# A change to a kernel

A Trainium2 kernel in raw Bass. Each change is traced through the code before it is run; then its result is given, and at the end why.

## The inputs

From the reference program:

~~~python
D_MODEL = 1024
BATCH = 1
SEQ = 2048
DEPTH = 1
DEC_BATCH = 8
DEC_SEQ = 16
PAST_LEN = 128
CHUNK = 64
Q_BLOCK = 128
RMS_EPS = 1e-6
ATTN_WIDTH = D_MODEL // 2
A_HEAD_DIM = 64
A_HEADS = ATTN_WIDTH // (2 * A_HEAD_DIM)
QK_A = A_HEADS * 2 * A_HEAD_DIM
REC_WIDTH = D_MODEL - ATTN_WIDTH
R_HEADS = 4
R_DV = REC_WIDTH // R_HEADS
R_DK = 128
FK_R = R_HEADS * R_DK
SPLITS = list(np.cumsum([QK_A, QK_A, ATTN_WIDTH, FK_R, FK_R, REC_WIDTH])[:].tolist())
IN_COLS = 2 * QK_A + ATTN_WIDTH + 2 * FK_R + 2 * REC_WIDTH
MIX_WIDTH = ATTN_WIDTH + REC_WIDTH
N_GROUPS = 4
EXPERTS_PER_GROUP = 8
N_EXPERTS = N_GROUPS * EXPERTS_PER_GROUP
TOP_K = 2
D_EXPERT = 512
ROW_BLOCK = 128
kernel_name = "hymba_diffattn_hgrn2_hmoe_stream"
F32 = jnp.float32
_drawn_inputs = setup_inputs
def setup_inputs(seed: int = 0) -> dict:
    key = jax.random.key(seed)
    ks = jax.random.split(key, 24)
    nrm = lambda k, s, sc: jax.random.normal(k, s, F32) * sc
    gain = lambda k, s: 1.0 + 0.02 * jax.random.normal(k, s, F32)
    return {
        "x_prompt": nrm(ks[0], (BATCH, SEQ, D_MODEL), 1.0),
        "x_sample": nrm(ks[1], (DEC_BATCH, DEC_SEQ, D_MODEL), 1.0),
        "cache_k": nrm(ks[2], (DEPTH, DEC_BATCH, PAST_LEN, A_HEADS, 2 * A_HEAD_DIM), 1.0),
        "cache_v": nrm(ks[3], (DEPTH, DEC_BATCH, PAST_LEN, A_HEADS, 2 * A_HEAD_DIM), 1.0),
        "state_rec": nrm(ks[4], (DEPTH, DEC_BATCH, R_HEADS, R_DK, R_DV), 0.5),
        "w_in": nrm(ks[5], (DEPTH, D_MODEL, IN_COLS), D_MODEL ** -0.5),
        "lam_q1": nrm(ks[6], (DEPTH, A_HEAD_DIM), 0.1),
        "lam_k1": nrm(ks[7], (DEPTH, A_HEAD_DIM), 0.1),
        "lam_q2": nrm(ks[8], (DEPTH, A_HEAD_DIM), 0.1),
        "lam_k2": nrm(ks[9], (DEPTH, A_HEAD_DIM), 0.1),
        "subln_w": gain(ks[10], (DEPTH, 2 * A_HEAD_DIM)),
        "lb_param": nrm(ks[11], (DEPTH + 1, FK_R), 0.5),
        "gnorm_w": gain(ks[12], (DEPTH, R_DV)),
        "w_out": nrm(ks[13], (DEPTH, MIX_WIDTH, D_MODEL), MIX_WIDTH ** -0.5),
        "norm1_w": gain(ks[14], (DEPTH, D_MODEL)),
        "norm2_w": gain(ks[15], (DEPTH, D_MODEL)),
        "w_group": nrm(ks[16], (DEPTH, D_MODEL, N_GROUPS), D_MODEL ** -0.5),
        "w_router": nrm(ks[17], (DEPTH, D_MODEL, N_EXPERTS), D_MODEL ** -0.5),
        "w_e_gate": nrm(ks[18], (DEPTH, N_EXPERTS, D_MODEL, D_EXPERT), D_MODEL ** -0.5),
        "w_e_up": nrm(ks[19], (DEPTH, N_EXPERTS, D_MODEL, D_EXPERT), D_MODEL ** -0.5),
        "w_e_down": nrm(ks[20], (DEPTH, N_EXPERTS, D_EXPERT, D_MODEL), D_EXPERT ** -0.5),
        "final_w": gain(ks[21], (D_MODEL,)),
    }
def setup_inputs(seed=0):
    import zlib
    import numpy as np
    out = dict(_drawn_inputs(seed))
    spreads = {}
    factors = {'lam_k2': 6.252,
     'subln_w': 2.707,
     'gnorm_w': 12.038,
     'final_w': 7.493,
     'lam_q1': 3.599,
     'norm2_w': 4.285}
    for name, (base, spread) in spreads.items():
        noise = np.random.default_rng([zlib.crc32(name.encode()), seed]).standard_normal(out[name].shape)
        drawn = base * np.exp(spread * noise) if base else spread * noise
        out[name] = __import__('jax').numpy.asarray(drawn.astype(out[name].dtype))
    for name, factor in factors.items():
        out[name] = (out[name] * factor).astype(out[name].dtype)
    return out
~~~

## The kernel

This version passes the check below. Parts that the changes do not touch are left out, as marked.

~~~python
from contextlib import ExitStack
import concourse.bass as bass
from concourse import mybir
P = 128
D = 1024
DC = D // P
SEQ = 2048
NT = SEQ // P
TILES = NT + 1
HEADS = 4
HW = 512
EPS = 1e-6
N_GRP = 4
N_EXP = 32
LOGITS = N_GRP + N_EXP
D_EXP = 512
QUEUE = TILES * P
PAD_ROWS = P // 2
N_BLOCKS = 2 * TILES + N_EXP - 1
# ... lines 20 to 24 left out
I32 = mybir.dt.int32
# ... lines 26 to 30 left out
AX = mybir.AxisListType
# ... lines 32 to 35 left out
class Chain:
    def __init__(self, eng, sem):
        self.eng, self.sem, self.base, self.n = eng, sem, 0, 0
    def loop(self, i, per_iter):
        self.start, self.n = self.base + self.n, 0
        self.base = i * per_iter + self.start
# ... lines 42 to 44 left out
        self.base, self.n = self.start + trips * self.per_iter, 0
    def after(self, ins):
        ins.then_inc(self.sem, 1)
        self.n += 1
        self.eng.wait_ge(self.sem, self.base + self.n)
# ... lines 50 to 54 left out
    def sem(name):
        held.append(nc.alloc_semaphore(name))
        return held[-1]
# ... lines 58 to 61 left out
def wait(eng, sem, value):
    if not isinstance(value, int) or value > 0:
        eng.wait_ge(sem, value)
# ... lines 65 to 73 left out
def project(nc, dr, consts):
    ident = consts["ident"]
    with ExitStack() as ctx:
        sb = lambda n, s, d=F32: ctx.enter_context(nc.sbuf_tensor(n, s, d))
        ps = lambda n, s, d=F32: ctx.enter_context(nc.psum_tensor(n, s, d))
        sem = stage_semaphores(nc, ctx)
# ... lines 80 to 99 left out
        gate = sb("gate", [P, HW])
        gnrow = sb("gnorm_row", [P, P])
        diff = sb("level_decay", [P, 2, HW])
        X = sb("level_operand", [P, 2, HW])
# ... lines 104 to 120 left out
        lps = [ps(f"level_psum{s}", [P, HW]) for s in range(2)]
# ... lines 122 to 153 left out
        def _(sp):
# ... lines 155 to 159 left out
            sp.dma_start(n1[:, :], dr["norm1_w"].to_broadcast([P, D])).then_inc(row_in, 16)
# ... lines 161 to 209 left out
        def _(pool):
# ... lines 211 to 226 left out
            pool.affine_select(out=rowmask[:, :], in_=rowmask[:, :], compare_op=ALU.is_ge, fill=0.0, base=DEC - 1,
                               pattern=[[DEC, DEC_B]], channel_multiplier=-1).then_inc(masks_ok, 1)
# ... lines 229 to 251 left out
        def _(act):
            chain = Chain(act, act_step)
            act.sem_inc(z_act, 1)
            act.wait_ge(row_in, 64)
            act.wait_ge(consts["sem"], consts["n"])
# ... lines 257 to 290 left out
            def expg(t, u):
                act.wait_ge(z_dve, 4 * t + 5)
                wait(act, orow_ok, t)
                nc.scalar.activation(gate[:, :], gr[:, u, :], ACT.Exp, scale=-1.0).then_inc(eg_ok, 1)
# ... lines 295 to 351 left out
        def _(dve):
            chain = Chain(dve, dve_step)
            dve.sem_inc(z_dve, 1)
            tt, ts, stt = nc.vector.tensor_tensor, nc.vector.tensor_scalar, nc.vector.scalar_tensor_tensor
            dve.wait_ge(row_in, 64)
            dve.wait_ge(consts["sem"], consts["n"])
# ... lines 358 to 361 left out
            tt(oml[:, :], lbp[:, 1, :], lbp[:, 0, :], ALU.subtract).then_inc(lb_e, 1)
# ... lines 363 to 367 left out
            dve.sem_inc(s_ok, 1)
            def make_h(t):
                dve.wait_ge(rstd_ok, t + 1)
                wait(dve, hT_ps, t)
                stt(out=h[:, :], in0=x[:, :], scalar=st[:, 2:3], in1=n1[:, :], op0=ALU.mult, op1=ALU.mult).then_inc(h_ok, 1)
# ... lines 373 to 381 left out
            def forget(t, u):
# ... lines 383 to 389 left out
                ts(k[:, u, :], F[:, :], -1.0, 1.0, ALU.mult, ALU.add).then_inc(f_ok, 1)
            def silu_q(t, u):
# ... lines 392 to 394 left out
                tt(q[:, u, :], qraw[:, :], eq[:, :], ALU.mult).then_inc(qk_ok, 1)
            def scan(t, u):
# ... lines 397 to 399 left out
                nc.vector.tensor_tensor_scan(bcum[:, u, :], reset[:, :], F[:, :], 0.0, ALU.mult, ALU.add).then_inc(b_ok, 1)
            def decayed(t, u):
# ... lines 402 to 407 left out
                tt(kd[:, :], k[:, u, :], dl[:, :], ALU.mult).then_inc(qek_ok, 1)
            def operand(t, u, pos, m):
# ... lines 410 to 416 left out
                tt(v(X[:, s, :])[:, :, 1, :], v(q[:, u, :])[:, :, 1, :], v(diff[:, s, :])[:, :, 1, :], ALU.mult).then_inc(X_ok, 1)
            def merge(t, pos, m):
                dve.wait_ge(lv_ps, 8 * t + pos + 1)
                dve.sem_inc(merge_turn, 1)
# ... lines 421 to 611 left out
            pe.wait_ge(consts["sem"], consts["n"])
# ... lines 613 to 635 left out
def attend(nc, dr, consts):
    ident = consts["ident"]
# ... lines 638 to 646 left out
    def each_head(eng, step, chain=None, per_head=0):
# ... lines 648 to 658 left out
    with ExitStack() as ctx:
        sb = lambda n, s, d=F32: ctx.enter_context(nc.sbuf_tensor(n, s, d))
        ps = lambda n, s, d=F32: ctx.enter_context(nc.psum_tensor(n, s, d))
        sem = stage_semaphores(nc, ctx)
# ... lines 663 to 679 left out
        q_in, k_in, v_in = ([sem(f"att_{n}_loaded{g}") for g in range(4)] for n in "qkv")
# ... lines 681 to 687 left out
        fac_ok, w1_ok, stand = sem("factors_ready"), sem("second_map_weighed"), sem("p2_pool_stand")
# ... lines 689 to 691 left out
        def _(sp):
# ... lines 693 to 700 left out
            with sp.Fori(0, HEADS) as h:
                for i in range(NT):
                    sp.wait_ge(o_ok, h * NT + i + 1)
                    sp.dma_start(att[i][:, bass.ds(h * P, P)], o[:, i % 2, :]).then_inc(att_out[i % 2], 16)
                    sp.wait_ge(att_out[i % 2], (h * (NT // 2) + i // 2) * 16 + 16)
                    sp.sem_inc(o_free, 1)
        @block.gpsimd
        def _(pool):
            with pool.Fori(0, HEADS) as h:
                for i in range(NT):
                    pool.wait_ge(fac_ok, h * NT + i + 1)
                    for s in range(NSEG[i]):
                        k0, kw = seg_of(i)[s]
                        p1 = pr[:, i % 4, 1, k0 * P:(k0 + kw) * P]
                        pool.sem_inc(stand, 1)
                        pool.tensor_scalar(p1, p1, fac[:, i % 2, 1, s:s + 1], 1.0, ALU.mult, ALU.mult).then_inc(w1_ok, 1)
        @block.scalar
        def _(act):
            act.sem_inc(e_ok, 2)
            act.sem_inc(wt_sb, 2)
# ... lines 721 to 757 left out
        def _(dve):
            chain = Chain(dve, dve_step)
            tt, ts, stt = nc.vector.tensor_tensor, nc.vector.tensor_scalar, nc.vector.scalar_tensor_tensor
            red = nc.vector.tensor_reduce
            dve.sem_inc(o_free, 2)
            dve.wait_ge(lam_in, 64)
            chain.after(tt(lamv[:, 0:4:2, :], lamv[:, 0:4:2, :], lamv[:, 1:4:2, :], ALU.mult))
            red(lamd[:, 2:4], lamv[:, 0:4:2, :], AX.X, ALU.add).then_inc(lam_e, 1)
# ... lines 766 to 768 left out
            tt(coef[:, 1:2], lamd[:, 1:2], lamd[:, 0:1], ALU.subtract).then_inc(lam_e, 1)
# ... lines 770 to 779 left out
            def seg_max(h, i, s):
# ... lines 781 to 786 left out
                red(nmax[:, i % 2, :, s:s + 1], sp_[:, :, 0:kw * P], AX.X, ALU.max, negate=True).then_inc(m_ok, 1)
            def row_max(h, i):
                dve.wait_ge(m_ok, h * PER_HEAD + BASE[i] + NSEG[i])
                red(tot[:, i % 2, 0:2], nmax[:, i % 2, :, 0:NSEG[i]], AX.X, ALU.min).then_inc(nM_ok, 1)
# ... lines 791 to 801 left out
            def weigh(h, i, s):
# ... lines 803 to 806 left out
                stt(out=pr[:, r, 0, c], in0=pr[:, r, 0, c], scalar=fac[:, b, 0, s:s + 1], in1=pr[:, r, 1, c],
                    op0=ALU.mult, op1=ALU.add).then_inc(w_ok, 1)
# ... lines 809 to 813 left out
            def step(h, i):
                cur = NSEG[i] if i < NT else 0
                h1, i1, mid = tile_before(h, i, 1)
                h3, i3, done = tile_before(h, i, 3)
# ... lines 818 to 837 left out
        def _(pe):
            pe.sem_inc(pv, 2)
# ... lines 840 to 851 left out
            def turn(h, i, s):
# ... lines 853 to 860 left out
                if s == NSEG[i] - 1:
                    pe.wait_ge(tg_ps, n + 1)
                    pe.sem_inc(wt_tile, 1)
# ... lines 864 to 889 left out
def attend_sample(nc, dr, consts):
    ident = consts["ident"]
    scale = 64 ** -0.5
    WIN = P + DEC
    with ExitStack() as ctx:
        sb = lambda n, s, d=F32: ctx.enter_context(nc.sbuf_tensor(n, s, d))
        ps = lambda n, s, d=F32: ctx.enter_context(nc.psum_tensor(n, s, d))
        sem = stage_semaphores(nc, ctx)
# ... lines 898 to 935 left out
        def _(pool):
# ... lines 937 to 941 left out
            pool.affine_select(out=own, in_=own, compare_op=ALU.is_ge, fill=HIDDEN, base=DEC - 1,
                               pattern=[[DEC, DEC_B], [0, DEC]], channel_multiplier=-1).then_inc(hide_ok, 1)
# ... lines 944 to 956 left out
        def _(dve):
            chain = Chain(dve, step)
            tt, ts, stt = nc.vector.tensor_tensor, nc.vector.tensor_scalar, nc.vector.scalar_tensor_tensor
            red = nc.vector.tensor_reduce
            dve.wait_ge(lam_in, 64)
            chain.after(tt(lamv[:, 0:4:2, :], lamv[:, 0:4:2, :], lamv[:, 1:4:2, :], ALU.mult))
            red(lamd[:, 2:4], lamv[:, 0:4:2, :], AX.X, ALU.add).then_inc(lam_e, 1)
# ... lines 964 to 968 left out
            tt(coef[:, 1:2], lamd[:, 1:2], lamd[:, 0:1], ALU.subtract).then_inc(lam_e, 1)
# ... lines 970 to 973 left out
            for h in range(HEADS):
# ... lines 975 to 986 left out
                red(nM[:, :], s_sb[:, :, :], AX.X, ALU.max, negate=True).then_inc(m_ok, 1)
# ... lines 988 to 991 left out
                stt(out=s_sb[:, 0, :], in0=s_sb[:, 0, :], scalar=rz[:, 0:1], in1=s_sb[:, 1, :], op0=ALU.mult,
                    op1=ALU.add).then_inc(w_ok, 1)
# ... lines 994 to 1000 left out
        def _(pe):
            pe.wait_ge(kc_in, 16)
            for h in range(HEADS):
                hc = slice(h * P, (h + 1) * P)
                wait(pe, kT_ok, h)
                for b in range(DEC_B):
                    mm = pe.transpose(kps[:, b // 4, (b % 4) * P:(b % 4 + 1) * P], kc[:, b, hc], ident[:, :])
# ... lines 1008 to 1019 left out
                for b in range(2):
                    mm = pe.transpose(tps[:, b * P:(b + 1) * P], s_sb[:, 0, b * P:(b + 1) * P], ident[:, :])
                mm.then_inc(t_ps, 1)
                pe.wait_ge(t_ok, h + 1)
                pe.wait_ge(vc_in, 16)
                for b in range(DEC_B):
                    pe.matmul(ops[:, hc], ww[:, b * P:(b + 1) * P], vc[:, b, hc], start=(b == 0), stop=False)
                mm = pe.matmul(ops[:, hc], wn[:, :], vn[:, hc], start=False, stop=True)
# ... lines 1028 to 1034 stand in the diff
        ps = lambda n, s, d=F32: ctx.enter_context(nc.psum_tensor(n, s, d))
        sem = stage_semaphores(nc, ctx)
        wo = sb("w_out_sb", [P, DC, D])
        wr = sb("w_router_sb", [P, DC, LOGITS])
        n2 = sb("norm2_row", [P, D])
        sub = sb("subln_row", [P, P])
        m = sb("mix", [P, 2, D])
        x = sb("x_res", [P, 2, D])
        mT = sb("mix_T", [P, 2, DC, P])
        h = sb("h2", [P, 2, D])
        hT = sb("h2_T", [P, DC, P])
        junk = sb("square_out4", [P, D], BF16)
        ast = sb("att_stats", [P, 2, 12])
        st = sb("norm2_stats", [P, 4])
        zero = sb("zero_rows", [PAD_ROWS, D])
        glog = sb("group_logits", [P, 8])
        elog = sb("expert_logits", [P, N_EXP])
        elm = sb("masked_logits", [P, N_EXP])
# ... lines 1053 to 1056 left out
        oh = sb("one_hot", [P, 2, 2, N_EXP])
        both = sb("both_hot", [P, 2, N_EXP])
        place = sb("place", [P, N_EXP])
        hit = sb("hit", [P, 2, N_EXP])
        pos = sb("position", [P, 2])
        posi = sb("position_index", [P, 2, 2], U32)
        cnt = sb("expert_count", [P, N_EXP])
        slot = sb("slot_number", [P, TILES, 2], U32)
        init = sb("table_init", [109, 5, P], U32)
        e_of = sb("expert_row", [P, N_EXP])
        g_of = sb("group_row", [P, N_EXP])
        q_of = sb("queue_start_row", [P, N_EXP])
        tri = sb("earlier_tokens", [P, P])
        ones = sb("ones", [P, P])
        full = sb("entry_there", [P, N_EXP, TILES])
        rank = sb("entry_rank", [P, N_EXP * TILES])
        en_of = sb("entry_number", [P, N_EXP * TILES])
        ee_of = sb("entry_expert", [P, N_EXP, TILES])
        th_of = sb("entry_start", [P, TILES])
# ... lines 1076 to 1081 stand in the diff
        mps = ps("mix_T_psum", [P, 2, HW])
        yps = ps("y_psum", [P, 2, HW])
        hps = ps("h2_T_psum", [P, 2, HW])
        lps = ps("logit_psum", [P, HW])
        rps = ps("rank_psum", [P, 2, N_EXP])
        wo_in, rows_in = sem("w_out_loaded"), sem("stage4_rows_loaded")
# ... lines 1088 to 1097 left out
        stand, pool_stand = sem("dve_stand"), sem("pool_stand")
        blk_in, blk_ok, blk_ps = sem("block_rows_loaded"), sem("block_rows_as_floats"), sem("block_rows_in_psum")
        lst_ok, lst_ps, zero_ok = sem("list_ready"), sem("list_in_psum"), sem("zero_rows_ready")
# ... lines 1101 to 1104 left out
        def steps(eng, step, chain=None, per_step=0, last=NT):
            step(0, 0)
            step(1, 1)
            with eng.Fori(1, last // 2) as i:
# ... lines 1109 to 1112 left out
            if chain:
                chain.end_loop(last // 2 - 1)
            for t in range(last, STEPS):
# ... lines 1116 to 1119 left out
        def _(sp):
            sp.sem_inc(h_free, 2)
            def load_mix(t, u):
                wait(sp, mT_ps, t - 1)
                sp.dma_start(m[:, u, 0:HW], row(dr["att"], t)).then_inc(m_in[u], 16)
                sp.dma_start(m[:, u, HW:D], row(dr["rec"], t)).then_inc(m_in[u], 16)
# ... lines 1126 to 1129 left out
            def step(t, u):
                if isinstance(t, int) and t == 0:
# ... lines 1132 to 1135 left out
                    sp.dma_start(n2[:, :], dr["norm2_w"].to_broadcast([P, D])).then_inc(rows_in, 16)
# ... lines 1137 to 1143 left out
                if there(t - 1):
# ... lines 1145 to 1147 left out
                    sp.sem_inc(h_free, 1)
            with nc.allow_non_contiguous_dma(reason="router columns are short rows"):
                steps(sp, step, last=NT - 2)
# ... lines 1151 to 1154 left out
        def _(pool):
            chain = Chain(pool, pool_step)
            kw = dict(allow_small_or_imprecise_dtypes=True)
            chain.after(pool.iota(init[:, :, :], [[0, 5], [1, P]], base=2 * TILES * P, channel_multiplier=0))
            pool.dma_start(dr["table"].rearrange("(a b) r o -> a (b r o)", b=5), init[:, :, :].rearrange("a b r -> a (b r)")).then_inc(tab_out, 16)
            pool.iota(slot[:, :, :], [[2 * P, TILES], [1, 2]], base=0, channel_multiplier=2)
            pool.iota(e_of[:, :], [[1, N_EXP]], base=0, channel_multiplier=0, **kw)
            pool.iota(g_of[:, :], [[1, N_GRP], [0, N_EXP // N_GRP]], base=0, channel_multiplier=0, **kw)
            pool.iota(q_of[:, :], [[QUEUE, N_EXP]], base=0, channel_multiplier=0, **kw)
            pool.iota(en_of[:, :], [[1, N_EXP * TILES]], base=0, channel_multiplier=0, **kw)
# ... lines 1165 to 1170 stand in the diff
            pool.memset(zero[:, :], 0.0).then_inc(zero_ok, 1)
            pool.memset(ones[:, :], 1.0)
            chain.after(pool.memset(tri[:, :], 1.0))
            pool.affine_select(out=tri[:, :], in_=tri[:, :], compare_op=ALU.is_gt, fill=0.0, base=0,
                               pattern=[[1, P]], channel_multiplier=-1).then_inc(iota_ok, 1)
            pool.sem_inc(sc_free, 2)
            pool.wait_ge(tab_out, 16)
            def step(t, u):
                if there(t - 2):
                    pool.wait_ge(pos_ok, t)
                    pool.sem_inc(pool_stand, 1)
                    for c in range(2):
                        pool.indirect_dma_start(
                            out=dr["table"].rearrange("a r o -> (a r) o"),
                            out_offset=bass.IndirectOffsetOnAxis(ap=posi[:, u, c:c + 1], axis=0),
                            in_=slot_now[:, u, c:c + 1], in_offset=None).then_inc(sc_out, 16)
                    pool.wait_ge(sc_out, 32 * (t - 1))
                    pool.sem_inc(sc_free, 1)
            slot_now = posi[:, :, :]
            slot_now = keep["slot_now"]
            steps(pool, step)
            pool.wait_ge(lst_ok, 1)
            pool.indirect_dma_start(out=blk_rows[:, :], out_offset=None, in_=dr["table"].rearrange("a r o -> a (r o)"),
                                    in_offset=bass.IndirectOffsetOnAxis(ap=blk_at[:, :], axis=0)).then_inc(blk_in, 16)
        @block.scalar
        def _(act):
            chain = Chain(act, act_step)
            eps = consts["eps"][:, 0:1]
            def att_stats(t, u):
                act.wait_ge(m_in[u], 32 * (t // 2) + 32 if isinstance(t, int) else (t - u) * 16 + 32)
# ... lines 1201 to 1229 left out
            act.wait_ge(consts["sem"], consts["n"])
# ... lines 1231 to 1235 left out
        def _(dve):
            chain = Chain(dve, dve_step)
            tt, ts, stt = nc.vector.tensor_tensor, nc.vector.tensor_scalar, nc.vector.scalar_tensor_tensor
            red, cp = nc.vector.tensor_reduce, nc.vector.tensor_copy
# ... lines 1240 to 1251 left out
            def residual(t, u, half):
                c = slice(half * HW, (half + 1) * HW)
                dve.wait_ge(x_in[u], 16 * (t // 2) + 16 if isinstance(t, int) else (t - u) * 8 + 16)
                dve.wait_ge(y_ps, 2 * t + half + 1)
                tt(y[:, bass.ds(t, 1), c].rearrange("p o n -> p (o n)"), yps[:, half, :], x[:, u, c], ALU.add).then_inc(y_ok, 1)
            def copy_mT(t, u):
                dve.wait_ge(mT_ps, t + 1)
                cp(mT[:, u, 4:8, :].rearrange("p c t -> p (c t)"), mps[:, 1, :]).then_inc(mT_dve, 1)
            def route(t, u):
# ... lines 1261 to 1263 left out
                dve.sem_inc(stand, 1)
                chain.after(nc.vector.max(gtop[:, :], glog[:, :]))
                ts(rt[:, 0:1], gtop[:, 0:1], -1.0, None, ALU.mult).then_inc(gm_ok, 1)
# ... lines 1267 to 1272 left out
                dve.sem_inc(stand, 1)
                chain.after(nc.vector.max(etop[:, :], elm[:, :]))
                tt(rt[:, 2:3], etop[:, 1:2], etop[:, 0:1], ALU.subtract).then_inc(ev_ok, 1)
# ... lines 1276 to 1280 left out
                tt(both[:, u, :], oh[:, u, 0, :], oh[:, u, 1, :], ALU.add).then_inc(both_ok, 1)
            def gate(t):
# ... lines 1283 to 1288 left out
            def positions(t, u):
# ... lines 1290 to 1298 left out
                cp(posi[:, u, :], pos[:, :])
                cp(slot_now[:, u, :], slot[:, bass.ds(t, 1), :].rearrange("p o c -> p (o c)")).then_inc(pos_ok, 1)
            slot_now = keep["slot_now"]
            def step(t, u):
# ... lines 1303 to 1310 left out
                if there(t - 2):
                    gate(t - 2)
                if there(t - 1):
                    dve.wait_ge(hT_ps, t)
                    cp(hT[:, 4:8, :].rearrange("p c t -> p (c t)"), hps[:, 1, :]).then_inc(hT_dve, 1)
# ... lines 1316 to 1323 left out
            dve.sem_inc(pos_ok, 1)
            chain.after(ts(sub[:, :], sub[:, :], 1.0 - LAM_INIT, None, ALU.mult))
            mix(0, 0)
            copy_mT(0, 0)
            steps(dve, step, chain, 19)
            chain.after(tt(full[:, :, :], cnt[:, :, None].to_broadcast([P, N_EXP, TILES]),
                           th_of[:, None, :].to_broadcast([P, N_EXP, TILES]), ALU.is_gt))
            fl = full[:, :, :].rearrange("p e j -> p (e j)")
# ... lines 1332 to 1337 stand in the diff
            chain.after(tt(one_row[:, :], rank[:, :], ee_of[:, :, :].rearrange("p e j -> p (e j)"), ALU.mult))
# ... lines 1339 to 1353 stand in the diff
            def turn_mix(t, u):
                pe.wait_ge(mix_ok, t + 1)
                wait(pe, mT_act, t)
                wait(pe, mT_dve, t)
                for c in range(DC):
                    mm = pe.transpose(mps[:, c // 4, (c % 4) * P:(c % 4 + 1) * P], m[:, u, c * P:(c + 1) * P], ident[:, :])
                mm.then_inc(mT_ps, 1)
            def project_out(t, u, half):
                pe.wait_ge(mT_act, t + 1)
                pe.wait_ge(mT_dve, t + 1)
                wait(pe, y_ok, 2 * t - 1 + half)
                if isinstance(t, int) and t == 0:
                    pe.wait_ge(wo_in, 16)
                for c in range(DC):
                    mm = pe.matmul(yps[:, half, :], mT[:, u, c, :], wo[:, c, half * HW:(half + 1) * HW],
                                   start=(c == 0), stop=(c == DC - 1))
                mm.then_inc(y_ps, 1)
            def turn_h(t, u):
# ... lines 1372 to 1374 left out
                for c in range(DC):
                    mm = pe.transpose(hps[:, c // 4, (c % 4) * P:(c % 4 + 1) * P], h[:, u, c * P:(c + 1) * P], ident[:, :])
                mm.then_inc(hT_ps, 1)
            def logits(t, u):
# ... lines 1379 to 1381 left out
                for c in range(DC):
                    mm = pe.matmul(lps[:, 0:LOGITS], hT[:, c, :], wr[:, c, :], start=(c == 0), stop=(c == DC - 1))
                mm.then_inc(lg_ps, 1)
            def ranks(t, u):
# ... lines 1386 to 1388 left out
                pe.matmul(rps[:, 1, :], ones[:, :], both[:, u, :], start=True, stop=True).then_inc(rk_ps, 1)
# ... lines 1390 to 1398 left out
                if there(t):
                    project_out(t, u, 1)
                if there(t - 1):
                    logits(t - 1, 1 - u)
            pe.wait_ge(rows_in, 64)
# ... lines 1404 to 1418 stand in the diff
        ps = lambda n, s, d=F32: ctx.enter_context(nc.psum_tensor(n, s, d))
        sem = stage_semaphores(nc, ctx)
        wg, wu = sb("w_gate_sb", [P, 2, DC, D_EXP]), sb("w_up_sb", [P, 2, DC, D_EXP])
        wd = sb("w_down_sb", [P, 2, FC, D])
        slots = sb("block_slots", [P, 2], U32)
        toks = sb("block_tokens", [P, 2], U32)
        xg = sb("block_rows", [P, 2, D])
        xT = sb("block_rows_T", [P, 2, DC, P])
        sg = sb("silu_gate", [P, D_EXP])
        a = sb("hidden", [P, D_EXP])
        aT = sb("hidden_T", [P, 2, FC, P])
        out = sb("block_out", [P, 2, D])
        xps = ps("block_rows_T_psum", [P, 2, HW])
# ... lines 1432 to 1445 stand in the diff
            return eng.value_load(src, min_val=lo, max_val=hi)
        @block.sync
        def _(sp):
            n = load(sp, trips[0:1, 0:1], 1, MAXT)
# ... lines 1450 to 1475 stand in the diff
            col = lambda ap, b: ap[:, bass.ds(b, 1)]
            def gather(b, u):
                wait(pool, x_ps, b - 1)
                pool.tensor_copy(toks[:, u:u + 1], col(tok_all, b)).then_inc(tok_ok, 1)
                pool.wait_ge(tok_ok, b + 1)
                pool.sem_inc(stand, 1)
                pool.indirect_dma_start(out=xg[:, u, :], out_offset=None, in_=dr["h2"],
                                        in_offset=bass.IndirectOffsetOnAxis(ap=toks[:, u:u + 1], axis=0)).then_inc(x_in[u], 16)
            def scatter(b, u):
                wait(pool, o_out, 16 * b)
                pool.tensor_copy(slots[:, u:u + 1], col(slot_all, b)).then_inc(slot_ok, 1)
# ... lines 1487 to 1489 left out
                pool.sem_inc(stand, 1)
                pool.indirect_dma_start(out=dr["moe"], out_offset=bass.IndirectOffsetOnAxis(ap=slots[:, u:u + 1], axis=0),
# ... lines 1492 to 1498 left out
            with pool.Fori(1, n) as i:
# ... lines 1500 to 1507 left out
        def _(act):
            n = load(act, trips[0:1, 0:1], 1, MAXT)
            def copy_x(b, u):
                act.wait_ge(x_ps, b + 1)
                nc.scalar.copy(xT[:, u, 0:4, :].rearrange("p c t -> p (c t)"), xps[:, 0, :]).then_inc(x_act, 1)
            def gate(b):
                act.wait_ge(g_ps, b + 1)
                wait(act, a_ok, b)
                nc.scalar.activation(sg[:, :], gps[:, :], ACT.Exp, scale=-1.0).then_inc(eg_ok, 1)
            def copy_a(b, u):
                act.wait_ge(a_ps, b + 1)
                nc.scalar.copy(aT[:, u, :, :].rearrange("p c t -> p (c t)"), aps[:, :]).then_inc(aT_ok, 1)
            def copy_out(b, u):
                act.wait_ge(d_ps, b + 2)
                wait(act, o_out, 16 * b)
                nc.scalar.copy(out[:, u, 0:HW], dps[:, 0, :]).then_inc(d_act, 1)
            def blk(b, u):
                gate(b)
# ... lines 1526 to 1529 left out
            gate(0)
            copy_x(1, 1)
            copy_a(0, 0)
            blk(1, 1)
            blk(2, 0)
            with act.Fori(1, n) as i:
                blk(i * 2 + 1, 1)
                blk(i * 2 + 2, 0)
            copy_out(n * 2, 0)
        @block.vector
        def _(dve):
            chain = Chain(dve, step_)
            tt, ts, cp = nc.vector.tensor_tensor, nc.vector.tensor_scalar, nc.vector.tensor_copy
            n = load(dve, trips[0:1, 0:1], 1, MAXT)
            def copy_x(b, u):
                dve.wait_ge(x_ps, b + 1)
                cp(xT[:, u, 4:8, :].rearrange("p c t -> p (c t)"), xps[:, 1, :]).then_inc(x_dve, 1)
            def hidden(b):
                dve.wait_ge(eg_ok, b + 1)
# ... lines 1549 to 1555 stand in the diff
                dve.wait_ge(d_ps, b + 2)
                wait(dve, o_out, 16 * b)
                cp(out[:, u, HW:D], dps[:, 1, :]).then_inc(d_dve, 1)
            def blk(b, u):
                hidden(b)
                copy_out(b - 1, 1 - u)
# ... lines 1562 to 1565 left out
            blk(1, 1)
            blk(2, 0)
            with dve.Fori(1, n) as i:
                chain.loop(i - 1, 6)
                blk(i * 2 + 1, 1)
                blk(i * 2 + 2, 0)
            copy_out(n * 2, 0)
        @block.tensor
        def _(pe):
            n = load(pe, trips[0:1, 0:1], 1, MAXT)
            def turn_x(b, u):
                half = b // 2 if isinstance(b, int) else None
                pe.wait_ge(x_in[u], 16 * half + 16 if half is not None else (b - u) * 8 + 16)
                wait(pe, x_act, b)
                wait(pe, x_dve, b)
# ... lines 1581 to 1599 stand in the diff
                wait(pe, aT_ok, b)
                for c in range(FC):
# ... lines 1602 to 1614 stand in the diff
                gate_up(b, u)
# ... lines 1616 to 1621 stand in the diff
            turn_x(1, 1)
            turn_a(0, 0)
            blk(1, 1)
            blk(2, 0)
            with pe.Fori(1, n) as i:
                blk(i * 2 + 1, 1)
                blk(i * 2 + 2, 0)
            down(n * 2, 0)
def finish(nc, dr, consts, keep):
    y, gates = keep["y"], keep["gates"]
    with ExitStack() as ctx:
        sb = lambda n, s, d=F32: ctx.enter_context(nc.sbuf_tensor(n, s, d))
        sem = stage_semaphores(nc, ctx)
        e = sb("expert_rows", [P, 4, 2, D])
        fw = sb("final_row", [P, D])
        o = sb("y_out", [P, 2, D])
        junk = sb("square_out6", [P, D], BF16)
# ... lines 1639 to 1646 left out
        def _(sp):
            def load(t):
                wait(sp, y_ok, t - 3)
                sp.dma_start(e[:, t % 4, :, :].rearrange("p c d -> p (c d)"), moe[t]).then_inc(e_in[t % 4], 16)
            sp.dma_start(fw[:, :], dr["final_w"].to_broadcast([P, D])).then_inc(fw_in, 16)
            for t in range(3):
                load(t)
# ... lines 1654 to 1670 left out
        def _(dve):
            chain = Chain(dve, dve_step)
            stt = nc.vector.scalar_tensor_tensor
            dve.wait_ge(fw_in, 16)
            def add(t):
                dve.wait_ge(e_in[t % 4], 16 * (t // 4) + 16)
                chain.after(stt(out=y[:, t, :], in0=e[:, t % 4, 0, :], scalar=gates[:, t, 0:1], in1=y[:, t, :], op0=ALU.mult, op1=ALU.add))
                stt(out=y[:, t, :], in0=e[:, t % 4, 1, :], scalar=gates[:, t, 1:2], in1=y[:, t, :], op0=ALU.mult, op1=ALU.add).then_inc(y_ok, 1)
            add(0)
            for t in range(TILES):
                if t + 1 < TILES:
                    add(t + 1)
                dve.wait_ge(r_ok, t + 1)
                wait(dve, o_out[t % 2], 16 * (t // 2))
                stt(out=o[:, t % 2, :], in0=y[:, t, :], scalar=st[:, t, 2:3], in1=fw[:, :], op0=ALU.mult, op1=ALU.mult).then_inc(o_ok, 1)
def make_consts(nc, ctx):
    sb = lambda n, s, d=F32: ctx.enter_context(nc.sbuf_tensor(n, s, d))
    sem = lambda n: ctx.enter_context(nc.semaphore(n))
    c = {"ident": sb("ident", [P, P]), "eps": sb("eps_col", [P, 1])}
    c["sem"] = sem("consts_ready")
    c["zeroed"] = sem("consts_zeroed")
    with nc.Block() as block:
        @block.gpsimd
        def _(g):
            g.memset(c["ident"][:, :], 0.0).then_inc(c["zeroed"], 1)
            g.memset(c["eps"][:, :], EPS).then_inc(c["sem"], 1)
            g.wait_ge(c["zeroed"], 1)
            g.affine_select(out=c["ident"][:, :], in_=c["ident"][:, :], compare_op=ALU.not_equal, fill=1.0,
                            base=0, pattern=[[-1, P]], channel_multiplier=1).then_inc(c["sem"], 1)
    c["n"] = 2
    return c
def build(nc, dr):
# ... lines 1703 to 1705 left out
    dr["table"] = nc.dram_tensor("scratch_table", [N_EXP * TILES + 1, P, 1], U32, kind="Internal").ap()
    dr["h2"] = nc.dram_tensor("scratch_h2", [TILES * P + PAD_ROWS, D], F32, kind="Internal").ap()
    dr["moe"] = nc.dram_tensor("scratch_moe", [2 * (TILES * P + PAD_ROWS), D], F32, kind="Internal").ap()
    with ExitStack() as ctx:
        consts = make_consts(nc, ctx)
        project(nc, dr, consts)
# ... lines 1712 to 1720 stand in the diff
_INS = ['x_prompt', 'x_sample', 'cache_k', 'cache_v', 'state_rec', 'w_in', 'lam_q1', 'lam_k1', 'lam_q2', 'lam_k2',
        'subln_w', 'lb_param', 'gnorm_w', 'w_out', 'norm1_w', 'norm2_w', 'w_group', 'w_router', 'w_e_gate', 'w_e_up',
        'w_e_down', 'final_w']
_OUTS = [('y_prompt', (1, 2048, 1024)), ('y_sample', (8, 16, 1024)), ('k_prompt', (1, 1, 2048, 4, 128)),
         ('v_prompt', (1, 1, 2048, 4, 128)), ('state_prompt', (1, 1, 4, 128, 128)), ('k_sample', (1, 8, 16, 4, 128)),
# ... lines 1726 to 1744 left out
~~~

## The check

Each version is built for the chip and then run in the instruction-level simulator with its race detector on. The run must end, and the outputs must be finite and agree with the reference within bounds. A version can fail by a data race, a semaphore race, a deadlock, NaN or inf, wrong values, a read of memory that it has not written, or a refusal by the build. The simulator fills memory that was never written with NaN and refuses most reads of bytes that still belong to an earlier tile.

## Change 1, to the kernel above

~~~diff
--- before.py
+++ after.py
@@ -1028,7 +1028,7 @@
                 mm.then_inc(o_ps, 1)
 def mix_and_route(nc, dr, consts, keep):
     ident = consts["ident"]
-    y, gates, work, trips = keep["y"], keep["gates"], keep["work"], keep["trips"]
+    y, gates, trips, last_run = keep["y"], keep["gates"], keep["trips"], keep["last_run"]
     slot_all, tok_all = keep["slot_all"], keep["tok_all"]
     with ExitStack() as ctx:
         sb = lambda n, s, d=F32: ctx.enter_context(nc.sbuf_tensor(n, s, d))
@@ -1076,6 +1076,11 @@
         one_row = sb("one_row", [P, N_EXP * TILES])
         me = sb("list_place", [P, 1])
         lst = sb("block_list", [P, 4])
+        run_rank = sb("run_rank", [P, N_EXP])
+        run_hit = sb("run_hit", [P, N_EXP])
+        run_row = sb("run_row", [P, N_EXP])
+        lists = sb("run_lists", [P, 4])
+        half = sb("half_run", [P, 1], I32)
         blk_at = sb("block_queue_row", [P, 1], U32)
         blk_rows = sb("block_queue_rows", [P, P], U32)
         blk = sb("block_queue_floats", [P, P])
@@ -1165,6 +1170,7 @@
             pool.iota(ee_of[:, :, :], [[1, N_EXP], [0, TILES]], base=0, channel_multiplier=0, **kw)
             pool.iota(th_of[:, :], [[P, TILES]], base=0, channel_multiplier=0, **kw)
             pool.iota(me[:, :], [[0, 1]], base=1, channel_multiplier=1, **kw)
+            pool.iota(keep["run_slot"][:, :], [[0, P // 2], [-1, 2]], base=1, channel_multiplier=0)
             pool.memset(one_row[:, :], 1.0)
             pool.memset(cnt[:, :], 0.0)
             pool.memset(glog[:, :], 4 * HIDDEN)
@@ -1332,6 +1338,15 @@
             chain.after(nc.vector.tensor_tensor_scan(rank[:, :], one_row[:, :], fl, 0.0, ALU.mult, ALU.add))
             chain.after(cp(lst[:, 2:3], rank[:, N_EXP * TILES - 1:N_EXP * TILES]))
             chain.after(tt(rank[:, :], rank[:, :], fl, ALU.mult))
+            there0 = full[:, :, 0]
+            chain.after(nc.vector.tensor_tensor_scan(run_rank[:, :], ones[:, 0:N_EXP], there0, 0.0, ALU.mult, ALU.add))
+            ts(last_run[:, :], run_rank[0:1, N_EXP - 1:N_EXP], -1.0, None, ALU.add)
+            chain.after(tt(run_hit[:, :], run_rank[:, :], there0, ALU.mult))
+            chain.after(ts(run_hit[:, :], run_hit[:, :], me[:, 0:1], None, ALU.is_equal))
+            chain.after(tt(run_row[:, :], run_hit[:, :], e_of[:, :], ALU.mult))
+            chain.after(red(lists[:, 0:1], run_row[:, :], AX.X, ALU.add))
+            chain.after(tt(run_row[:, :], run_hit[:, :], rank[:, :].rearrange("p (e j) -> p e j", j=TILES)[:, :, 0], ALU.mult))
+            chain.after(red(lists[:, 1:2], run_row[:, :], AX.X, ALU.add))
             chain.after(ts(rank[:, :], rank[:, :], me[:, 0:1], None, ALU.is_equal))
             chain.after(tt(one_row[:, :], rank[:, :], en_of[:, :], ALU.mult))
             chain.after(red(lst[:, 0:1], one_row[:, :], AX.X, ALU.add))
@@ -1339,15 +1354,24 @@
             chain.after(red(lst[:, 1:2], one_row[:, :], AX.X, ALU.add))
             chain.after(ts(lst[:, 3:4], me[:, :], lst[:, 2:3], float(N_EXP * TILES), ALU.is_gt, ALU.mult))
             chain.after(tt(lst[:, 0:1], lst[:, 0:1], lst[:, 3:4], ALU.add))
-            chain.after(ts(lst[:, 2:3], lst[:, 2:3], 0.5, -0.25, ALU.mult, ALU.add))
             cp(blk_at[:, :], lst[:, 0:1]).then_inc(lst_ok, 1)
+            chain.after(tt(lst[:, 1:2], lst[:, 1:2], lst[:, 3:4], ALU.add))
+            ts(trips[:, :], lst[0:1, 2:3], 0.5, -0.25, ALU.mult, ALU.add)
+            chain.after(ts(run_hit[:, :], e_of[:, :], lst[:, 1:2], None, ALU.is_le))
+            chain.after(tt(run_hit[:, :], run_hit[:, :], there0, ALU.mult))
+            chain.after(red(lists[:, 2:3], run_hit[:, :], AX.X, ALU.add))
+            chain.after(ts(half[:, :], lists[:, 2:3], 0.5, -0.25, ALU.mult, ALU.add))
+            chain.after(cp(lst[:, 3:4], half[:, :]))
+            stt(out=lists[:, 3:4], in0=lst[:, 3:4], scalar=-2.0, in1=lists[:, 2:3], op0=ALU.mult, op1=ALU.add).then_inc(lst_ok, 1)
             dve.wait_ge(lst_ps, 1)
-            cp(work[:, :], lps[0:1, 0:P])
-            chain.after(cp(trips[:, :], lps[0:1, P:P + 1]))
+            cp(keep["run_expert"][:, :], lps[0:1, 0:P])
+            cp(keep["run_before"][:, 1:P], lps[0:1, P:2 * P - 1])
+            cp(keep["block_run"][:, :], lps[0:1, 2 * P:3 * P])
+            cp(keep["block_slot"][:, :], lps[0:1, 3 * P:4 * P])
             dve.wait_ge(blk_in, 16)
             cp(blk[:, :], blk_rows[:, :]).then_inc(blk_ok, 1)
             dve.wait_ge(blk_ps, 1)
-            chain.after(cp(slot_all[:, :], lps[:, 2 * P:3 * P]))
+            chain.after(cp(slot_all[:, :], yps[:, 0, 0:P]))
             ts(tok_all[:, :], slot_all[:, :], 0.5, -0.25, ALU.mult, ALU.add)
         @block.tensor
         def _(pe):
@@ -1404,15 +1428,15 @@
             pe.wait_ge(iota_ok, 1)
             turn_mix(0, 0)
             steps(pe, step)
-            pe.wait_ge(lst_ok, 1)
-            for c in range(2):
-                mm = pe.matmul(lps[0:1, c * P:(c + 1) * P], lst[:, c + 1:c + 2], ident[:, :], start=True, stop=True)
+            pe.wait_ge(lst_ok, 2)
+            for c in range(4):
+                mm = pe.matmul(lps[0:1, c * P:(c + 1) * P], lists[:, c:c + 1], ident[:, :], start=True, stop=True)
             mm.then_inc(lst_ps, 1)
             pe.wait_ge(blk_ok, 1)
-            pe.transpose(lps[:, 2 * P:3 * P], blk[:, :], ident[:, :]).then_inc(blk_ps, 1)
+            pe.transpose(yps[:, 0, 0:P], blk[:, :], ident[:, :]).then_inc(blk_ps, 1)
 def experts(nc, dr, consts, keep):
     ident = consts["ident"]
-    work, trips, slot_all, tok_all = keep["work"], keep["trips"], keep["slot_all"], keep["tok_all"]
+    trips, slot_all, tok_all = keep["trips"], keep["slot_all"], keep["tok_all"]
     FC = D_EXP // P
     with ExitStack() as ctx:
         sb = lambda n, s, d=F32: ctx.enter_context(nc.sbuf_tensor(n, s, d))
@@ -1432,14 +1456,15 @@
         gps, ups = ps("gate_psum", [P, D_EXP]), ps("up_psum", [P, D_EXP])
         aps = ps("hidden_T_psum", [P, HW])
         dps = ps("down_psum", [P, 2, HW])
-        g_in, u_in, d_in = ([sem(f"w_{n}_loaded{u}") for u in range(2)] for n in ("gate", "up", "down"))
+        g_in, u_in, d_in = (sem(f"w_{n}_loaded") for n in ("gate", "up", "down"))
+        g_run, u_run, d_run = (sem(f"w_{n}_of_run") for n in ("gate", "up", "down"))
         slot_ok, x_in, o_out = sem("slots_ready"), [sem(f"rows_gathered{u}") for u in range(2)], sem("rows_scattered")
         tok_ok, x_ps, x_act, x_dve = sem("tokens_ready"), sem("rows_T_in_psum"), sem("rows_T_half0"), sem("rows_T_half1")
         g_ps, u_ps, eg_ok, a_ok = sem("gate_in_psum"), sem("up_in_psum"), sem("gate_exp_ready"), sem("hidden_ready")
         a_ps, aT_ok, d_ps, d_act, d_dve = (sem("hidden_T_in_psum"), sem("hidden_T_ready"), sem("down_in_psum"),
                                            sem("out_half0"), sem("out_half1"))
         step_ = sem("p5_dve_step")
-        stand = sem("p5_pool_stand")
+        stand, sp_stand = sem("p5_pool_stand"), sem("p5_sync_stand")
         block = ctx.enter_context(nc.Block())
         MAXT = (N_BLOCKS - 1) // 2
         def load(eng, src, lo, hi):
@@ -1450,26 +1475,37 @@
             wgv = dr["w_e_gate"].rearrange("l e (c p) f -> (l e) p c f", p=P)
             wuv = dr["w_e_up"].rearrange("l e (c p) f -> (l e) p c f", p=P)
             wdv = dr["w_e_down"].rearrange("l e (c p) d -> (l e) p c d", p=P)
-            def gate_up(b, u):
-                e = load(sp, work[0:1, bass.ds(b, 1)], 0, N_EXP - 1)
-                wait(sp, u_ps, b - 1)
-                for v, w, arrived in ((wgv, wg, g_in), (wuv, wu, u_in)):
-                    sp.dma_start(w[:, u, :, :], v[bass.ds(e, 1)].rearrange("o p c n -> (o p) c n")).then_inc(arrived[u], 16)
-            def down(b, u):
-                e = load(sp, work[0:1, bass.ds(b, 1)], 0, N_EXP - 1)
-                wait(sp, d_ps, b)
-                sp.dma_start(wd[:, u, :, :], wdv[bass.ds(e, 1)].rearrange("o p c n -> (o p) c n")).then_inc(d_in[u], 16)
-            gate_up(0, 0)
-            down(0, 0)
-            gate_up(1, 1)
-            down(1, 1)
-            gate_up(2, 0)
-            with sp.Fori(1, n) as i:
-                down(i * 2, 0)
-                gate_up(i * 2 + 1, 1)
-                down(i * 2 + 1, 1)
-                gate_up(i * 2 + 2, 0)
-            down(n * 2, 0)
+            def fetch(r, done, parts):
+                entry = lambda name, lo, hi: load(sp, keep[name][0:1, bass.ds(r, 1)], lo, hi)
+                e, slot = entry("run_expert", 0, N_EXP - 1), entry("run_slot", 0, 1)
+                if not isinstance(r, int) or r > 0:
+                    sp.wait_ge(done, entry("run_before", 1, N_BLOCKS))
+                    sp.sem_inc(sp_stand, 1)
+                for v, w, arrived in parts:
+                    sp.dma_start(w[:, bass.ds(slot, 1), :, :].rearrange("p o c n -> p (o c) n"),
+                                 v[bass.ds(e, 1)].rearrange("o p c n -> (o p) c n")).then_inc(arrived, 16)
+            def gate_up(r):
+                fetch(r, u_ps, ((wgv, wg, g_in), (wuv, wu, u_in)))
+            def down(r):
+                fetch(r, d_ps, ((wdv, wd, d_in),))
+            def arrived(r, *pairs):
+                for loaded, of_run in pairs:
+                    sp.wait_ge(loaded, r * 16 + 16)
+                    sp.sem_inc(of_run, 1)
+            last = load(sp, keep["last_run"][0:1, 0:1], 1, N_EXP - 1)
+            gate_up(0)
+            down(0)
+            arrived(0, (g_in, g_run), (u_in, u_run))
+            gate_up(1)
+            arrived(0, (d_in, d_run))
+            arrived(1, (g_in, g_run), (u_in, u_run))
+            with sp.Fori(2, last + 1) as r:
+                gate_up(r)
+                down(r - 1)
+                arrived(r - 1, (d_in, d_run))
+                arrived(r, (g_in, g_run), (u_in, u_run))
+            down(last)
+            arrived(last, (d_in, d_run))
         @block.gpsimd
         def _(pool):
             n = load(pool, trips[0:1, 0:1], 1, MAXT)
@@ -1549,7 +1585,7 @@
                 chain.after(ts(sg[:, :], sg[:, :], 1.0, None, ALU.add))
                 chain.after(nc.vector.reciprocal(sg[:, :], sg[:, :]))
                 chain.after(tt(sg[:, :], gps[:, :], sg[:, :], ALU.mult))
-                dve.wait_ge(u_ps, b + 1)
+                dve.wait_ge(u_ps, b + 2)
                 wait(dve, a_ps, b)
                 tt(a[:, :], ups[:, :], sg[:, :], ALU.mult).then_inc(a_ok, 1)
             def copy_out(b, u):
@@ -1581,19 +1617,23 @@
                 for c in range(DC):
                     mm = pe.transpose(xps[:, c // 4, (c % 4) * P:(c % 4 + 1) * P], xg[:, u, c * P:(c + 1) * P], ident[:, :])
                 mm.then_inc(x_ps, 1)
-            def in_count(b, u):
-                return 16 * (b // 2) + 16 if isinstance(b, int) else (b - u) * 8 + 16
+            def run_of(b):
+                return (load(pe, keep["block_run"][0:1, bass.ds(b, 1)], 1, N_EXP),
+                        load(pe, keep["block_slot"][0:1, bass.ds(b, 1)], 0, 1))
+            def part(w, slot, c, cols=slice(None)):
+                return w[:, bass.ds(slot, 1), c, cols].rearrange("p o n -> p (o n)")
             def gate_up(b, u):
+                run, slot = run_of(b)
                 pe.wait_ge(x_act, b + 1)
                 pe.wait_ge(x_dve, b + 1)
                 wait(pe, a_ok, b)
-                pe.wait_ge(g_in[u], in_count(b, u))
+                pe.wait_ge(g_run, run)
                 for c in range(DC):
-                    mm = pe.matmul(gps[:, :], xT[:, u, c, :], wg[:, u, c, :], start=(c == 0), stop=(c == DC - 1))
+                    mm = pe.matmul(gps[:, :], xT[:, u, c, :], part(wg, slot, c), start=(c == 0), stop=(c == DC - 1))
                 mm.then_inc(g_ps, 1)
-                pe.wait_ge(u_in[u], in_count(b, u))
+                pe.wait_ge(u_run, run)
                 for c in range(DC):
-                    mm = pe.matmul(ups[:, :], xT[:, u, c, :], wu[:, u, c, :], start=(c == 0), stop=(c == DC - 1))
+                    mm = pe.matmul(ups[:, :], xT[:, u, c, :], part(wu, slot, c), start=(c == 0), stop=(c == DC - 1))
                 mm.then_inc(u_ps, 1)
             def turn_a(b, u):
                 pe.wait_ge(a_ok, b + 1)
@@ -1602,13 +1642,14 @@
                     mm = pe.transpose(aps[:, c * P:(c + 1) * P], a[:, c * P:(c + 1) * P], ident[:, :])
                 mm.then_inc(a_ps, 1)
             def down(b, u):
+                run, slot = run_of(b)
                 pe.wait_ge(aT_ok, b + 1)
-                pe.wait_ge(d_in[u], in_count(b, u))
+                pe.wait_ge(d_run, run)
                 wait(pe, d_act, b)
                 wait(pe, d_dve, b)
                 for half in range(2):
                     for c in range(FC):
-                        mm = pe.matmul(dps[:, half, :], aT[:, u, c, :], wd[:, u, c, half * HW:(half + 1) * HW],
+                        mm = pe.matmul(dps[:, half, :], aT[:, u, c, :], part(wd, slot, c, slice(half * HW, (half + 1) * HW)),
                                        start=(c == 0), stop=(c == FC - 1))
                 mm.then_inc(d_ps, 1)
             def blk(b, u):
@@ -1616,6 +1657,7 @@
                 down(b - 1, 1 - u)
                 turn_x(b + 1, 1 - u)
                 turn_a(b, u)
+            pe.sem_inc(u_ps, 1)
             pe.sem_inc(d_ps, 1)
             turn_x(0, 0)
             gate_up(0, 0)
@@ -1712,9 +1754,11 @@
         attend(nc, dr, consts)
         attend_sample(nc, dr, consts)
         sb = lambda n, s, d=F32: ctx.enter_context(nc.sbuf_tensor(n, s, d))
-        keep = {"y": sb("y_rows", [P, TILES, D]), "gates": sb("gates", [P, TILES, 2]), "work": sb("work_list", [1, P], I32),
+        keep = {"y": sb("y_rows", [P, TILES, D]), "gates": sb("gates", [P, TILES, 2]), "last_run": sb("last_run", [1, 1], I32),
                 "slot_all": sb("block_slots_all", [P, P], U32), "tok_all": sb("block_tokens_all", [P, P], U32),
                 "trips": sb("loop_trips", [1, 1], I32), "slot_now": sb("slot_now", [P, 2, 2], U32)}
+        for name in ("run_slot", "run_expert", "run_before", "block_run", "block_slot"):
+            keep[name] = sb(name, [1, P], I32)
         mix_and_route(nc, dr, consts, keep)
         experts(nc, dr, consts, keep)
         finish(nc, dr, consts, keep)
~~~

### Trace

1. Hunks in order.
- Head of `mix_and_route`: `work` dropped, `last_run` taken from `keep`.
- New SBUF: `run_rank`, `run_hit`, `run_row` `[P,32]`, `lists [P,4]`, `half [P,1]` I32.
- Pool: an `iota` into `keep["run_slot"]`, `[1,128]`.
- DVE: a run list is built after `rank` is masked by `fl`.
- DVE tail: `lst_ok` is incremented twice; `trips` is made directly; four rows are copied out of `lps`; `slot_all` is read from `yps`.
- PE tail: four matmuls fill `lps[0:1, 0:512]`; the transpose goes to `yps[:, 0, 0:P]`.
- `experts`: one loaded semaphore and one `_of_run` semaphore per weight, plus `sp_stand`.
- SP: weights are fetched per run, with slots chosen by a register.
- DVE `hidden`: `u_ps` wait `b + 1` becomes `b + 2`.
- PE: `run_of`, `part`, and `pe.sem_inc(u_ps, 1)`.
- `build`: five `[1,P]` I32 buffers and `last_run`; `work` gone.

2. Run list. Does `there0 = full[:, :, 0]` mark used experts? `th_of` is 0 at j=0, so it is `cnt > 0`, and `run_rank` is the inclusive count. `me` is p+1, so `run_hit` on partition p selects run p. `lists[:,0]` is its expert. `lists[:,1]` is the rank at (e,0), the 1-based index of its first block; the read stands before `ts(rank..., is_equal)`. If experts 0, 1, 2 have 3, 1, 2 blocks, column 0 is 0,1,2 and column 1 is 1,4,5. Partitions past the last run hold 0. Each producer of a later DVE operand is in `chain.after`. The unchained `last_run` and `trips` writes read `run_rank` and `lst[0:1,2:3]`, which nothing rewrites later.

3. Who writes `ones` before the scan reads it? The pool memsets it before the `affine_select` carrying `iota_ok`. PE waits `iota_ok` before its rank matmuls, and `cnt` depends on those. The DVE wait among the left-out lines cannot be checked directly, but `e_of` and `me` come from the same pool sequence and DVE already consumes PE results built on `ones`. The read is ordered.

4. Column 2 and the slot. `lst[:,1:2]` gets 544 added where `me` exceeds the total, so a padding block counts all runs and takes the last one. With 34 blocks, `trips` is 16.75 to 17 and blocks 0 to 34 run; block 34 has the last run's number and slot, inside the 1..32 bounds. The conversion must round to nearest: `tok_all` uses the same 0.5, -0.25 form, where slot 2 must give token 1, so it does. `half` for runs 1,2,3,4 is 0,1,1,2 and column 3 is 1,0,1,0. `run_slot` has base 1 and pattern `[[0,64],[-1,2]]`, also 1,0,1,0. SP and PE agree.

5. The removed chained halving of `lst[:,2:3]`: does anything still expect the halved value? `trips` now does that arithmetic itself on the unhalved total. `lst[:,3:4]` still holds the 544 mask when `lst[:,1:2]` is adjusted, and is overwritten by `half` only afterwards, chained. PE no longer reads `lst`.

6. Can PE see an unfinished `lists`? `pe.wait_ge(lst_ok, 2)` needs the last `stt`, which writes column 3; the other columns were chained before it. The pool waits for 1, which `cp(blk_at)` supplies. Both increments are from DVE in order, so 1 cannot be supplied by the later one first.

7. PSUM. Four outputs of 128 fp32 fill 512 columns, exactly one bank. Each matmul is a whole group with `start=True`; the Trainium skill says that flag clears bits, not data, so the earlier columns stay. PE increments `lst_ps` on the last matmul, and matmuls complete in program order. The transpose cannot remain at `lps[:, 2P:3P]` without replacing list data, and it has moved to `yps`. PE waits for `blk_ok`, incremented by DVE after its residual reads of `yps` and after the `lps` copies. No bank conflict remains.

8. `run_before[0]` is never written. Is it read? `fetch` skips that load for r=0, and the other calls are r=1, `r-1` from 1, r from 2, and `last` at least 1. `run_before[r]` is column 1 of run r-1, by the offset copy of 127 elements. All other list entries are written across 128 columns, and `run_slot` by the pool, all in the earlier stage.

9. Is `run_before` late enough for reuse? Run r takes the slot of run r-2. SP waits `u_ps >= first(r-1)+1`; PE seeds `u_ps` with 1, so real completions reach first(r-1), meaning every block of runs up to r-2 is finished. In the example, run 2 waits for 4, i.e. three real completions, which is all of run 0. The up matmuls follow the gate matmuls, so `u_ps` covers both weights. `d_ps` is also seeded by 1, so `wd` is covered. DVE's `b + 2` matches the seed: block 0 needs 2. No earlier value satisfies it.

10. Deadlock. SP order is gate(0), down(0), arrivals of gate and up 0, gate(1), arrival of down 0, arrivals 1, then for each r: gate(r), down(r-1), their arrivals. Take one-block runs. PE gate of block r needs `g_run` r+1. Before it PE has done gates up to r-1 and downs up to r-2. SP gate(r) needs r-1 real gate completions; down(r-1) needs r-2 real down completions, blocks 0 to r-3. Both are available, and `d_run` reaches r before `g_run` reaches r+1. Longer runs only add earlier PE work whose weights are already there: with 3 blocks in run 0, gate(2) waits for u_ps 4, and PE can finish the gate and up matmuls of blocks 0 to 2 with `g_run` 1 and `d_run` 1. At the end `down(last)` needs first(last-1) real downs, reached without run `last`'s own `wd`. No cycle.

11. Semaphore race through one loaded semaphore? `g_in` has one DMA at a time: gate(r) is issued after arrival r-1 was waited. `d_in` likewise, since down(r-1) follows arrival r-2. So 16r+16 can only be met by the full count of DMA r, which is the caution the Trainium skill gives about two DMAs sharing a semaphore. SP then increments `_of_run`, its only writer, and PE waits on that.

12. Loops. The `Fori(1, n)` use with tail `n*2` shows an exclusive end, so `Fori(2, last + 1)` covers 2..last and the tail loads `wd` for `last`.

13. Space and operands. SBUF in `experts` by bytes: weights 98304, xg/xT/out 24576, sg/a/aT 8192, small 16; `y` 69632, gates 136, slot and token lists 1024, run lists 2560, ident and eps 516, rest about 24. The sum is 204980, against about 212992. It fits by more than 7 KiB. Register-addressed moving operands and DMA destinations keep partitions in dim 0. Each unrolled `fetch` and `run_of` adds value loads, about 20 on PE; the register budget is not stated in the Trainium skill, so this stays as a small build risk.

14. Weighing. No ordering or value fault was found. The riskiest new access is the SP overwrite of a weight slot by run r; it closes on `sp.wait_ge(done, entry("run_before", 1, N_BLOCKS))` with the `u_ps` and `d_ps` seeds. The remaining doubt is register use in the build. The forecast is a pass.

Verdict before the run: it passes the check (chance of passing: 80 in 100).

### Result

The version passed the check.

## Why change 1 passed

A near version failed with a semaphore race:

~~~text
SemaphoreRace: SP (I-9099) waits for semaphore $102 w_gate_loaded >= 16, which can be met by SP (I-9022) (incremented it to 16) and also by SP (I-9065) (incremented it to 32): on hardware the wait may pass after either.
~~~

From that version to this one:

~~~diff
--- before.py
+++ after.py
@@ -1495,7 +1495,8 @@
             last = load(sp, keep["last_run"][0:1, 0:1], 1, N_EXP - 1)
             gate_up(0)
+            down(0)
+            arrived(0, (g_in, g_run), (u_in, u_run))
             gate_up(1)
-            down(0)
-            arrived(0, (g_in, g_run), (u_in, u_run), (d_in, d_run))
+            arrived(0, (d_in, d_run))
             arrived(1, (g_in, g_run), (u_in, u_run))
             with sp.Fori(2, last + 1) as r:
~~~

The change folds two loaded semaphores per weight into one, `(sem(f"w_{n}_loaded") for n in ("gate", "up", "down"))`. A wait for `r * 16 + 16` then means "run r has landed" only if the DMA of run r+1 is issued after that wait, or after the DMA of run r has landed. The easiest place to break this is the start, where runs 0 and 1 use different slots and nothing else delays `gate_up(1)`: `run_before[1]` is 1, and `pe.sem_inc(u_ps, 1)` already meets it.

The line that holds it is `arrived(0, (g_in, g_run), (u_in, u_run))`, placed before `gate_up(1)`. In the loop, `arrived(r, ...)` closes each pass before the next `gate_up`. `down(1)`, the first `down` in the loop, likewise follows `arrived(0, (d_in, d_run))`.

The near version issued `gate_up(1)` first. The message shows `w_gate_loaded >= 16` met by SP (I-9022), reaching 16, or SP (I-9065), reaching 32: likely the gate loads of runs 0 and 1. `w_up_loaded` had the same order, though the message names only gate.

The rule comes from the message, and the Trainium skill's DMA page agrees: with two DMAs in flight on one semaphore, the second's early engine increments can fill the first's count. On a chip PE could then multiply weights that have not landed (not run).

The trace in hindsight. The forecast was right. Step 11 decided it: `g_in` has one DMA at a time because gate(r) is issued only after arrival r-1, and `d_in` likewise. The near version broke this for `g_in` and `u_in`, not for `d_in`. Step 14 ranks the slot overwrite above it, which is a separate real risk, closed in step 9.

The counts hold: seeded `u_ps` 4 means 3 real completions, 34 blocks give 17 trips and blocks 0 to 34, the SBUF sum is 204980 bytes, and `run_of` makes 20 loads on PE.

Step 3 rests on a left-out DVE wait, and step 7's place for the residual reads on left-out calls of `residual`. The pass settles, for build and simulator, step 13's register doubt and the race question of step 3.

To carry over. When alternating DMA semaphores are merged into one, check from the first iteration on that, for each wait for a load's full count, the next load on that semaphore is issued after that wait or after the loads it counts have landed, even if the two loads fill different slots.
